# A change to a kernel

A Trainium2 kernel in raw Bass. Each change is traced through the code before it is run; then its result is given, and at the end why.

## The inputs

From the reference program:

~~~python
D_MODEL = 2048
BATCH = 1
SEQ = 256
DEPTH = 1
SGU_WIDTH = D_MODEL // 2
SGU_CHUNK = 128
SGU_GROUPS = 8
SGU_GROUP_DIM = SGU_WIDTH // SGU_GROUPS
HY_WIDTH = D_MODEL // 2
HY_ORDER = 2
HY_SHORT = 3
HY_EMB = 33
HY_BANDS = (HY_EMB - 1) // 2
HY_FILTER_HIDDEN = 64
HY_DIRS = 2
HY_DECAY_TARGET = 1e-2
HY_FAST_DECAY = 0.3
HY_SLOW_DECAY = 1.5
HY_FILTER_INIT_SCALE = 0.05
N_BRANCHES = 2
D_FF = 4 * D_MODEL
IN_WIDTH = 2 * SGU_WIDTH + (HY_ORDER + 1) * HY_WIDTH + N_BRANCHES * D_MODEL
N_MOD = 6
DEEPNORM_ALPHA = (2.0 * DEPTH) ** 0.25
DEEPNORM_BETA = (8.0 * DEPTH) ** -0.25
LN_EPS = 1e-5
DEPTH_2 = 2
PLE_DIM = 256
POOL_EXPAND = 2
E_POOL = POOL_EXPAND * D_MODEL
POOL_WINDOWS = (2, 4, 8, 16)
N_POOL_GROUPS = len(POOL_WINDOWS)
G_POOL = E_POOL // N_POOL_GROUPS
N_HEADS = D_MODEL // 128
Q_RANK = 512
KV_RANK = 512
NOPE_DIM = 128
ROPE_DIM = 64
V_DIM = 128
QK_DIM = NOPE_DIM + ROPE_DIM
E_MLA = N_HEADS * V_DIM
ROPE_THETA = 10000.0
Q_BLOCK = 128
NEG_INF = -1e30
def setup_inputs(seed=0):
    out = dict(first_inputs(seed))
    for name, value in second_inputs(seed + 1).items():
        if name != "x":
            out[name + "_2"] = value
    return out
def setup_inputs(seed=0):
    import zlib
    import numpy as np
    out = dict(_drawn_inputs(seed))
    spreads = {}
    factors = {'b_ada': 4.589,
     'b_in': 8.0,
     'sgu_ln_g': 8.0,
     'sgu_ln_b': 8.0,
     'sgu_b': 8.0,
     'hy_conv_b': 8.0,
     'hy_w1': 5.372,
     'hy_b1': 8.0,
     'hy_w2': 4.528,
     'hy_b2': 8.0,
     'hy_freq': 8.0,
     'hy_w3': 4.513,
     'b_o': 4.278,
     'b_m1': 8.0,
     'b_m2': 3.976,
     'post_norm_2': 2.74,
     'pool_scale_2': 3.306,
     'mla_q_norm_2': 5.577,
     'mla_kv_norm_2': 3.804,
     'ple_norm_2': 23.172}
    for name, (base, spread) in spreads.items():
        noise = np.random.default_rng([zlib.crc32(name.encode()), seed]).standard_normal(out[name].shape)
        drawn = base * np.exp(spread * noise) if base else spread * noise
        out[name] = __import__('jax').numpy.asarray(drawn.astype(out[name].dtype))
    for name, factor in factors.items():
        out[name] = (out[name] * factor).astype(out[name].dtype)
    return out
~~~

## The kernel

This version passes the check below. Parts that the changes do not touch are left out, as marked.

~~~python
from contextlib import ExitStack
import math
import numpy as np
import concourse.bass as bass
from concourse import mybir
from concourse.alu_op_type import AluOpType as ALU
F32 = mybir.dt.float32
F32R = mybir.dt.float32r
I32 = mybir.dt.int32
ACT = mybir.ActivationFunctionType
AX = mybir.AxisListType
ds = bass.ds
P = 128
S = 256
D = 2048
KT = D // P
W1 = D // 2
FF = 4 * D
CH = 512
# ... lines 20 to 38 left out
def tables():
# ... lines 40 to 49 left out
    deltas = np.abs(np.linspace(math.log(1e-2) / 1.5, math.log(1e-2) / 0.3, W1))[None, :]
    window = np.exp(-lin * deltas)
    pool = np.zeros((4, S, S))
    for j, width in enumerate((2, 4, 8, 16)):
# ... lines 54 to 59 left out
        "k_dft": dft.astype(f32), "k_feats": feats.astype(f32), "k_window": window.astype(f32),
        "k_pool": pool.astype(f32), "k_freq": freq.astype(f32), "k_ident": np.eye(P, dtype=f32),
    }
A2 = [("wwa", "wwa")] * 2
W2 = [("ww", "ww")] * 2
# ... lines 65 to 71 stand in the diff
    ("mla_in", 3, W2), ("k_pe", 1, [("w", "")]), ("w_uq", 1, [("w", "")] * 6), ("w_ukv", 1, [("w", "")] * 8),
    ("w_out", 2, W2), ("proj1", 1, [("ww", "")]), ("gate1", 2, W2),
]
class Stage:
    def __init__(self, kinds, first, rounds, chunks):
        self.first, self.rounds, self.chunks = first, rounds, chunks
        self.pattern = "".join(f + r for f, r in chunks)
        self.length = len(self.pattern)
        self.kinds = kinds
        self.size = UNIT
        assert rounds == 1 or self.length % SLOTS == 0
    def _line(self, of, i, at_least=False):
        values = [of(r) for r in range(self.rounds)]
        if isinstance(i, int):
            return values[i]
        slope = of(self.rounds - 1) - of(self.rounds - 2) if self.rounds > 1 else 0
        offset = max(v - slope * r for r, v in enumerate(values) if r)
        assert at_least or all(v == offset + slope * r for r, v in enumerate(values))
        return i * slope + offset
    def load(self, i, j):
        return self._line(lambda r: self.first + r * self.length + j, i)
    def before(self, kind, i, j):
        return self._line(lambda r: self.kinds[:self.first + r * self.length + j].count(kind), i)
    def slot(self, j):
# ... lines 96 to 101 left out
    def half(self, i, j):
        return self._line(lambda r: 2 * self.kinds[:self.first + r * self.length + j].count("w"), i)
    def half_slot(self, j, half):
        return (2 * self.kinds[:self.first + j].count("w") + half) % SLOTS
def stages():
    out, kinds = {}, "".join("".join(f + r for f, r in chunks) * n for _, n, chunks in STREAM)
    first = 0
    for name, rounds, chunks in STREAM:
# ... lines 110 to 113 left out
def rounds(eng, stage, body, last=False):
    n = stage.rounds
    end = n - 1 if last else n
    body(0)
    if end > 1:
        with eng.Fori(1, end) as i:
            body(i)
    if last and n > 1:
        body(n - 1)
def block_kernel(nc, a, out, upto=99, dump=None):
    ctx = ExitStack()
    ST = stages()
# ... lines 126 to 128 left out
    def at(name, kb, shape, dt=F32):
        return nc.alloc_sbuf_tensor_at(name, [P, *shape], dt, offset=16512 + int(kb * KB))
# ... lines 131 to 134 left out
    x_hi = at("x_hi", 80, [KT, S], F32R)
    x_lo = at("x_lo", 96, [KT, S], F32R)
    ya_hi = at("ya_hi", 64, [W1 // P, S], F32R)
    ya_lo = at("ya_lo", 72, [W1 // P, S], F32R)
# ... lines 139 to 152 left out
    vu = at("vu", 140, [2, 2, W1])
    sgu_g = at("sgu_g", 156, [W1])
    sgu_b = at("sgu_b", 160, [W1])
# ... lines 156 to 158 left out
    conv_w = at("conv_w", 172, [4, CH])
    spec = at("spec", 136, [4, CH])
    prod = at("prod", 144, [4, CH])
    part = at("part", 152, [2, CH])
    hy_v = [at(f"hy_v{i}", 156 + 12 * i, [2, CH]) for i in range(2)]
# ... lines 164 to 170 stand in the diff
    mix_b = at("mix_b", 160, [2, CH])
    normed = at("normed", 136, [2, D])
    bias_o = at("bias_o", 128, [D])
    ln_g = at("ln_g", 152, [D])
    ln_b = at("ln_b", 160, [D])
# ... lines 176 to 219 left out
    fm_b = at("fm_b", 203, [P])
    mod = at("mod", 203.5, [6, KT])
# ... lines 222 to 241 left out
    COL = dict(pool_scale=0, q_norm=32, kv_norm=36, sgu_b=40, c=48, ln1_g=64, ln1_b=80, b1=96, b2=97, freq=98)
    ps = ctx.enter_context(nc.psum_tensor("ps", [P, 8, CH], F32))
    fm_ps = [ps[:, 4 + 2 * g:6 + 2 * g, :].rearrange("p a (b s) -> p (a b) s", s=S) for g in range(2)]
# ... lines 245 to 252 left out
    half_used = sem("half_used")
# ... lines 254 to 256 left out
    ada_summed = sem("ada_summed")
    mod_ready = sem("mod_ready")
    pair_empty = sem("pair_empty")
    wide_empty = sem("wide_empty")
    fm_full = sem("fm_full")
    fm_empty = sem("fm_empty")
    fm_hi = sem("fm_hi")
    fm_lo = sem("fm_lo")
# ... lines 265 to 307 left out
    hy_prod = sem("hy_prod")
    hy_i = sem("hy_i")
    hy_gated = sem("hy_gated")
    gate_sig = sem("gate_sig")
    gate_stored = [sem(f"gate_stored{i}") for i in range(2)]
# ... lines 313 to 365 left out
    ADA_ACC = [0, 1, 1, 0, 1, 0]
    ADA_NTH = [1, 1, 2, 2, 3, 3]
    IN_COLS = ([W1, W1 + CH, 0, CH] + [2 * W1 + W1 * part_n + CH * b for b in range(2) for part_n in range(3)] +
               [5 * W1 + CH * n for n in range(8)])
    def chunk_end(st, i, c):
# ... lines 371 to 377 stand in the diff
        eng.wait_ge(semaphore, value)
    WIDE = ("w_o", "m2", "pool_out", "proj0", "gate0", "w_out", "proj1", "gate1")
    def wait_product(eng, st, t):
        if t == 0:
            eng.wait_ge(first_done, 1 + [ST[name] for name in WIDE].index(st))
        else:
            eng.wait_ge(half_used, end(st))
# ... lines 385 to 387 left out
    def _(sync):
        def load(st, i, j, src):
            slot = st.slot(j)
            kind = st.pattern[j]
            used_w, used_a = st.freed("w", i, j) * 2, st.freed("a", i, j)
            if not isinstance(used_w, int) or used_w > 0:
                wait_apart(sync, lo_split, used_w)
            if not isinstance(used_a, int) or used_a > 0:
                wait_apart(sync, ada_added, used_a)
            size = 1
            for n in src.shape[1:]:
                size *= n
            dst = raw[slot][:, 0:size]
            if len(src.shape) == 3:
                dst = dst.rearrange("p (k n) -> p k n", k=src.shape[1])
            sync.dma_start(dst, src).then_inc(raw_full[slot], 16)
        def by_chunk(w, q, col, kts=4, width=CH):
            return w.rearrange("(k p) n -> p k n", p=P)[:, kts * q:kts * (q + 1), ds(col, width)]
        def by_row(w, k):
            return w.rearrange("(k p) n -> p k n", p=P)[:, ds(k, 1), :]
        w_ada = a["w_ada"][0].rearrange("(k p) n -> p k n", p=P)
        def ada(n, block_n):
            col = ADA_COLS[block_n] * D
            return w_ada[:, ds(n, 1), col:col + D]
        def load_bias(n, col):
            slot = n % 2 if isinstance(n, int) else None
            if n >= 2:
                sync.wait_ge(pair_empty, n - 1)
            sync.dma_start(bias_bc[slot][:], a["b_in"][0, col:col + CH].partition_broadcast(P)) \
                .then_inc(bias_full[slot], 16)
        st = ST["ada"]
        for i in range(8):
            for j in range(4):
                load(st, i, j, ada(4 * (i % 4) + j, i // 4))
        w_in = a["w_in"][0]
        chunk = 0
        kk = 0
        for name in ("in_vu", "in_h", "in_h2", "in_g"):
            st = ST[name]
            for i in range(st.rounds):
                w = 0
                for j, kind in enumerate(st.pattern):
                    if kind == "a":
                        load(st, i, j, ada(kk % 16, 2 + kk // 16))
                        kk += 1
                        continue
                    load(st, i, j, by_chunk(w_in, w % 4, IN_COLS[chunk]))
                    if w % 4 == 2:
                        load_bias(chunk, IN_COLS[chunk])
                    w += 1
                    chunk += w % 4 == 0
        if upto < 2:
# ... lines 440 to 460 stand in the diff
            def body(i):
                w = b = 0
                for j, kind in enumerate(st.pattern):
                    if kind == "a":
                        load(st, i, j, ada(i * 4 + b, 5))
                        b += 1
                    else:
                        load(st, i, j, by_chunk(w_m1, w % 4, i * (2 * CH) + (before + w // 4) * CH))
                        w += 1
            if with_ada:
                for i in range(st.rounds):
                    body(i)
            else:
                rounds(sync, st, body)
        m1("m1a", 0, True)
        m1("m1b", 8, False)
        rows(ST["m2"], a["w_m2"][0])
# ... lines 478 to 480 left out
        def chunks(st, w, col):
# ... lines 482 to 486 left out
        st = ST["pool_g"]
        w_group = a["pool_w_group_2"][0].rearrange("g (k p) n -> p g k n", p=P)
        def pool_round(i):
            j = 0
            for c in range(2):
                for q in range(2):
                    src = w_group[:, ds(i, 1), 4 * q:4 * q + 4, c * CH:(c + 1) * CH].rearrange("p g k n -> p (g k) n")
# ... lines 494 to 505 left out
        st = ST["mla_in"]
# ... lines 507 to 528 left out
    def _(pool):
        steps = [0]
        def then(ins):
            steps[0] += 1
            ins.then_inc(g_step, 1)
            pool.wait_ge(g_step, steps[0])
# ... lines 535 to 539 left out
        def start_acc(b):
            buf = acc[ADA_ACC[b]]
            nc.gpsimd.memset(buf[:], 0.0).then_inc(acc_zeroed, 1)
            pool.wait_ge(acc_zeroed, b + 1)
            col = ADA_COLS[b] * D
            pool.dma_start(buf[0:1, :], a["b_ada"][:, col:col + D]).then_inc(acc_ready[ADA_ACC[b]], 16)
# ... lines 546 to 560 left out
        pool.wait_ge(mod_ready, 2)
# ... lines 562 to 578 left out
        pool.wait_ge(fm_full, 4)
        load_conv_w(0)
        for n in range(6):
            if n == 1:
                start_acc(3)
            pool.wait_ge(zh_stored[n % 2], 16 * (n // 2 + 1))
            col = IN_COLS[4 + n] - 2 * W1
# ... lines 586 to 595 stand in the diff
            pool.wait_ge(conv_w_in, 32 * (n + 1))
            pool.wait_ge(conv_loaded, 48 * (n + 1))
            w = [conv_w[:, j:j + 1, :].to_broadcast([P, 2, CH]) for j in range(4)]
            for j in range(3):
                ins = nc.gpsimd.tensor_tensor(conv_in[:, j], conv_in[:, j], w[j], ALU.mult)
            then(ins)
            then(nc.gpsimd.tensor_tensor(conv_in[:, 0], conv_in[:, 0], conv_in[:, 1], ALU.add))
            then(nc.gpsimd.tensor_tensor(conv_in[:, 0], conv_in[:, 0], conv_in[:, 2], ALU.add))
            if n:
                pool.wait_ge(conv_stored, 16 * n)
            nc.gpsimd.tensor_tensor(conv_out[:], conv_in[:, 0], w[3], ALU.add).then_inc(conv_done, 1)
            pool.wait_ge(conv_done, n + 1)
            pool.dma_start(conv_dram[n], conv_out[:].rearrange("p t n -> p (t n)")).then_inc(conv_stored, 16)
            if n < 5:
                load_conv_w(n + 1)
# ... lines 611 to 616 stand in the diff
            pool.wait_ge(hy_gated, n)
            load_skip(n)
            if n == 1:
                pool.wait_ge(conv_stored, 96)
                load_block(4, hy_x[0][:], hy_x_in[0])
            if n == 2:
# ... lines 623 to 644 stand in the diff
        pool.dma_start(ln_g[:], a["ln1_g"][0].partition_broadcast(P)).then_inc(ln_consts, 16)
        pool.dma_start(ln_b[:], a["ln1_b"][0].partition_broadcast(P)).then_inc(ln_consts, 16)
        def pre_add(bias, gate, ready):
            then(nc.gpsimd.tensor_tensor(bias[:], bias[:], gate[:], ALU.mult))
            for t in range(2):
                then(nc.gpsimd.tensor_scalar(res[:, t], res[:, t], ALPHA, 1.0, ALU.mult, ALU.mult))
                nc.gpsimd.tensor_tensor(res[:, t], res[:, t], bias[:], ALU.add).then_inc(pre_ready, 1)
        pool.wait_ge(mod_ready, 4)
# ... lines 653 to 656 left out
        pool.wait_ge(wide_empty, 2)
        start_acc(5)
        for t in range(2):
            pool.wait_ge(normed_ready, t + 1)
            then(nc.gpsimd.tensor_tensor(res[:, t], normed[:, t], ln_g[:], ALU.mult))
            nc.gpsimd.tensor_tensor(res[:, t], res[:, t], ln_b[:], ALU.add).then_inc(x1_ready, 1)
        pool.wait_ge(x1_ready, 2)
        pool.wait_ge(fm_lo, 16)
# ... lines 665 to 668 left out
        pool.wait_ge(fm_lo, 20)
# ... lines 670 to 673 left out
        pool.wait_ge(wide_empty, 4)
# ... lines 675 to 677 left out
        pool.wait_ge(fm_full, 44)
# ... lines 679 to 684 left out
        pool.wait_ge(half_used, ST["w_ukv"].half(0, 7) + 2)
        then(nc.gpsimd.memset(mask[:], 0.0))
        for b in (0, 2):
            nc.gpsimd.affine_select(out=mask[:, b], in_=mask[:, b], compare_op=ALU.is_ge, fill=NEG, base=0,
                                    pattern=[[-1, P]], channel_multiplier=1).then_inc(mask_ready, 1)
# ... lines 690 to 692 left out
        pool.wait_ge(fm_full, 67)
        pool.dma_start(post_g1[:], a["post_norm_2"][1].partition_broadcast(P)).then_inc(post_in[1], 16)
    @block.tensor
    def _(pe):
        mm = nc.tensor.matmul
        def products(st, i, j, half, kt, hi, lo, banks, first, last, tiles=(0, 1)):
            slot = st.half_slot(j, half)
            pe.wait_ge(lo_split, st.half(i, j) + half + 1)
            for c in range(2):
                wh, wl = (w[slot][:, c * CH:(c + 1) * CH] for w in (w_hi, w_lo))
                k = kt + c if isinstance(kt, int) else kt[0]
                start, stop = (first and c == 0, last and c == 1) if isinstance(kt, int) else (first, last)
                for t in tiles:
                    bank = banks(c, t)
                    xh, xl = (x[:, k, t * P:(t + 1) * P] for x in (hi, lo))
                    mm(bank, xh, wl, start=start, stop=False)
                    mm(bank, xh, wh, start=False, stop=False)
                    ins = mm(bank, xl, wh, start=False, stop=stop)
            if 1 in tiles:
                ins.then_inc(half_used, 1)
            elif last and half == 1:
                ins.then_inc(first_done, 1)
        def pair(m):
            return lambda c, t: ps[:, 2 * m + t, :]
        def wide(half):
            return lambda c, t: ps[:, 4 * t + 2 * half + c, :]
        def chunk(st, i, c, m, m_static, hi, lo, kts=KT):
            j = sum(len(f + r) for f, r in st.chunks[:c])
            if not isinstance(m, int) or m >= 2:
                pe.wait_ge(pair_empty, m - 1)
            kt = 0
            for kind in "".join(st.chunks[c]):
                if kind == "w":
                    for half in range(2):
                        products(st, i, j, half, kt, hi, lo, pair(m_static % 2), kt == 0, kt + 2 == kts)
                        kt += 2
                j += 1
        def turn(g, src, q, slot=None):
            slot = g % 2 if slot is None else slot
            if not isinstance(g, int) or g >= 2:
                pe.wait_ge(fm_empty, g - 1)
            for k in range(4):
                for t in range(2):
                    ins = nc.tensor.transpose(fm_ps[slot][:, k, t * P:(t + 1) * P],
                                              src[:, t, (4 * q + k) * P:(4 * q + k + 1) * P], ident[:])
            ins.then_inc(fm_full, 1)
        def wide_products(st, s, hi, lo, kts, jit=False, kt0=0):
            def body(i):
                j = 0
                for c, kinds in enumerate(st.chunks):
                    n = i * len(st.chunks) + c
                    if s is not None:
# ... lines 745 to 757 stand in the diff
            else:
                for i in range(st.rounds):
                    body(i)
        def turn_heads(g, q):
            pe.wait_ge(fm_empty, g - 1)
            for k in range(4):
                for t in range(2):
                    ins = nc.tensor.transpose(fm_ps[g % 2][:, k, t * P:(t + 1) * P],
                                              q_tm[:, t, 4 * q + k, 0:VD], ident[:])
            ins.then_inc(fm_full, 1)
# ... lines 768 to 806 left out
        def ada_sum(b, bank):
            pe.wait_ge(ada_added, 16 * (b + 1))
            for k in range(KT):
                ins = mm(ps[:, bank, k:k + 1], acc[ADA_ACC[b]][:, k * P:(k + 1) * P], ones[:, 0:1],
                         start=True, stop=True)
            ins.then_inc(ada_summed, 1)
# ... lines 813 to 818 left out
        def first_chunk(st, groups, kts=KT):
            for g in range(4):
                pe.wait_ge(fm_lo, groups + g + 1)
# ... lines 822 to 825 left out
        st = ST["in_vu"]
        pe.wait_ge(mod_ready, 2)
# ... lines 828 to 831 left out
        st = ST["in_h"]
# ... lines 833 to 841 left out
        st = ST["in_h2"]
        for c in range(2):
            chunk(st, 0, c, 8 + c, c, x_hi, x_lo)
        pe.wait_ge(sgu_out, 1)
        turn(4, vu[:, 1], 0)
        turn(5, vu[:, 1], 1)
        pe.wait_ge(fm_empty, 5)
        ada_sum(2, 4)
        def forward(n):
            b, o = n // 2, n % 2
            if n == 0:
                pe.wait_ge(mod_ready, 3)
                pe.wait_ge(fm_empty, 6)
            else:
# ... lines 856 to 863 stand in the diff
                        ins = mm(ps[:, 4 + 2 * m + f, :], dft[:, m, t, f * P:(f + 1) * P], hy_v[b][:, t, :],
                                 start=t == 0, stop=t == 1)
            ins.then_inc(hy_f, 1)
        def inverse(n):
            pe.wait_ge(hy_prod, n + 1)
# ... lines 869 to 874 left out
        st = ST["in_g"]
        for n in range(8):
            chunk(st, n // 2, n % 2, 10 + n, n, x_hi, x_lo)
            if n % 2 == 0:
# ... lines 879 to 898 stand in the diff
        pe.wait_ge(mix_ready, 4)
        turn(11, mixed[1], 0)
        pe.wait_ge(pair_empty, 26)
        pe.wait_ge(ada_added, 16 * 4)
# ... lines 903 to 918 stand in the diff
                    n = i * 2 + (before + c)
                    if isinstance(n, int) and n == 0:
                        first_chunk(st, 12)
                    else:
                        chunk(st, i, c, n + 26, c, x_hi, x_lo)
                    if not isinstance(n, int) or n > 0:
                        pe.wait_ge(pair_empty, n + 26)
                        turn(n + 15, ff_stage[1 - c], 0, slot=(1 + c) % 2)
            return body
        rounds(pe, st, m1_round(st, 0))
        rounds(pe, ST["m1b"], m1_round(ST["m1b"], 8))
        pe.wait_ge(pair_empty, 42)
        turn(31, ff_stage[1], 0)
# ... lines 932 to 934 left out
        ins.then_inc(ada_summed, 1)
        pe.wait_ge(g2_ready, 1)
        pe.wait_ge(fm_empty, 32)
# ... lines 938 to 943 left out
        st = ST["pool_u"]
        def pool_turn(g, n_group, c):
            pe.wait_ge(fm_empty, g - 1)
            slot = (g % 2) if isinstance(g, int) else c
# ... lines 948 to 954 left out
            ins.then_inc(fm_full, 1)
# ... lines 956 to 969 left out
        def pool_g_round(i):
            pe.wait_ge(fm_lo, i * 2 + 38)
# ... lines 972 to 985 left out
        pe.wait_ge(fm_empty, 51)
# ... lines 987 to 991 left out
        ins.then_inc(fm_full, 1)
        pe.wait_ge(pair_empty, 66)
        pe.wait_ge(fm_empty, 53)
        wide_products(ST["pool_out"], 45, x_hi, x_lo, E_POOL // P, jit=True)
        pe.wait_ge(wide_empty, 6)
        wide_products(ST["proj0"], None, p_hi, p_lo, 2)
        pe.wait_ge(wide_empty, 7)
# ... lines 999 to 1002 left out
        pe.wait_ge(fm_empty, 57)
# ... lines 1004 to 1006 left out
        pe.wait_ge(wide_empty, 9)
# ... lines 1008 to 1010 left out
        st = ST["mla_in"]
# ... lines 1012 to 1014 left out
        st = ST["k_pe"]
        pe.wait_ge(pair_empty, 71)
        for half in range(2):
            pe.wait_ge(lo_split, st.half(0, 0) + half + 1)
            slot = st.half_slot(0, half)
# ... lines 1020 to 1028 left out
            ins.then_inc(half_used, 1)
# ... lines 1030 to 1032 left out
        for name, which, kts, m in (("w_uq", 0, 6, 73), ("w_ukv", 1, 8, 79)):
            st = ST[name]
            pe.wait_ge(fm_lo, 62 + which)
# ... lines 1036 to 1083 left out
        pe.wait_ge(fm_empty, 63)
# ... lines 1085 to 1101 left out
        pe.wait_ge(fm_empty, 67)
        wide_products(ST["w_out"], 63, x_hi, x_lo, KT)
        pe.wait_ge(wide_empty, 11)
        wide_products(ST["proj1"], None, p_hi, p_lo, 2, kt0=2)
        pe.wait_ge(wide_empty, 12)
# ... lines 1107 to 1110 left out
        pe.wait_ge(fm_empty, 71)
        wide_products(ST["gate1"], 67, x_hi, x_lo, KT)
    @block.scalar
    def _(act):
        steps = [0]
        def then(ins):
            steps[0] += 1
            ins.then_inc(s_step, 1)
            act.wait_ge(s_step, steps[0])
        def round_unit(st, i, j):
            for half in range(2):
                h = st.half(i, j) + half
                if half == 0:
                    act.wait_ge(raw_full[st.slot(j)], st.landed(i, j))
                if not isinstance(h, int) or h >= SLOTS:
                    act.wait_ge(half_used, h - (SLOTS - 1))
# ... lines 1127 to 1129 left out
        def run(st, i, hook, before=None):
            j = 0
            if before and isinstance(i, int) and i == 0:
                before()
            for c, (front, rest) in enumerate(st.chunks):
                for n, kind in enumerate(front + rest):
                    if n == len(front):
                        hook(i, c)
                    if kind == "w":
                        round_unit(st, i, j)
                    j += 1
                if not rest:
                    hook(i, c)
        def no(i, c):
            pass
        def group(g, s, hi, read):
            group_read(g, s, read)
            group_round(g, s, hi)
        def group_read(g, s, read):
            y = y_fm[s % 2]
# ... lines 1150 to 1156 stand in the diff
                for k in range(4):
                    ins = read(k, y[:, k], ps_g[:, k])
            ins.then_inc(fm_empty, 1)
        def group_round(g, s, hi):
            act.wait_ge(fm_empty, g + 1)
            nc.scalar.copy(hi, y_fm[s % 2][:]).then_inc(fm_hi, 1)
# ... lines 1163 to 1169 left out
        def rows(name):
            return a[name].rearrange("a (k p) -> (a k) p", p=P)
        vectors = [
            (ident[:], a["k_ident"]), (rows_a[0:64, :], rows("b_m1")), (rows_a[64:96, :], rows("pre_norm_2")),
            (rows_a[96:128, :], rows("ple_norm_2")), (pos_i[0:2, :], rows("positions_2")),
            (rows_b[0:32, :], rows("pool_scale_2")), (rows_b[32:36, :], rows("mla_q_norm_2")),
# ... lines 1176 to 1189 left out
        for dst, src in vectors:
            act.dma_start(dst, src).then_inc(vectors_in, 16)
        for n, (dst, src) in enumerate(matrices):
            act.dma_start(dst, src).then_inc(hidden_in if n < 4 else matrices_in, 16)
        act.wait_ge(vectors_out, 1)
        nc.scalar.activation(sig_c[:], fm_b[:, COL["c"]:COL["c"] + KT], ACT.Sigmoid).then_inc(c_sig, 1)
# ... lines 1196 to 1213 left out
        act.wait_ge(mod_ready, 2)
# ... lines 1215 to 1220 left out
        st = ST["in_vu"]
# ... lines 1222 to 1237 left out
        st = ST["in_h"]
# ... lines 1239 to 1241 left out
        def gate(n):
            act.wait_ge(pair_empty, 10 + n + 1)
            nc.scalar.activation(gate_out[n % 2][:], gate_out[n % 2][:], ACT.Sigmoid).then_inc(gate_sig, 1)
            act.wait_ge(gate_sig, n + 1)
            act.dma_start(gate_dram[:, n * CH:(n + 1) * CH].rearrange("(t p) n -> p t n", p=P), gate_out[n % 2][:]) \
                .then_inc(gate_stored[n % 2], 16)
        def in_g(i, c):
# ... lines 1249 to 1251 left out
                for q in range(2):
                    group_read(4 + q, 4 + q, None)
            else:
                gate(n - 1)
            if n == 3:
# ... lines 1257 to 1275 stand in the diff
        run(st, 1, no)
        sums = [0]
        def root(t, src):
            sums[0] += 1
            nc.scalar.activation(normed[:, t], src, ACT.Square, accum_out=ss[:, t, 0:1]).then_inc(squares, 1)
# ... lines 1281 to 1295 left out
        def relu2(n, c):
            wait_apart(act, fm_full, n + 17)
# ... lines 1298 to 1300 left out
            ins.then_inc(fm_empty, 1)
            wait_apart(act, fm_empty, n + 17)
# ... lines 1303 to 1314 left out
        def jit(src, n, c):
            nc.scalar.copy(x_hi[:, 4 * c:4 * c + 4], src[:, ds(n * 4, 4)]).then_inc(fm_hi, 1)
# ... lines 1317 to 1327 left out
        def pool_copy(n, c):
            wait_apart(act, fm_full, n + 37)
            nc.scalar.copy(pooled[:, ds(n * 4, 4)], fm_ps[c]).then_inc(fm_empty, 1)
# ... lines 1331 to 1343 left out
        def pool_sigmoid(i, c):
            n = i * 2 + c
            act.wait_ge(half_used, chunk_end(ST["pool_g"], i, 2 * c + 1))
# ... lines 1347 to 1349 left out
        def pool_scaled(i, c):
            n = i * 2 + c
            act.wait_ge(fm_full, n + 45)
            wait_apart(act, fm_lo, i * 2 + 38)
# ... lines 1354 to 1356 left out
            ins.then_inc(fm_empty, 1)
        def pool_g_hook(i, c):
# ... lines 1359 to 1371 left out
            if c == 3 and not (isinstance(i, int) and i == 3):
                wait_apart(act, half_used, chunk_end(ST["pool_g"], i, 2))
# ... lines 1374 to 1403 left out
        def mla_sigmoid(n):
            act.wait_ge(half_used, chunk_end(ST["mla_in"], n // 2, n % 2))
# ... lines 1406 to 1488 left out
    def _(dve):
        steps = [0]
        tt, tsc, stt = nc.vector.tensor_tensor, nc.vector.tensor_scalar, nc.vector.scalar_tensor_tensor
        def then(ins):
            steps[0] += 1
            ins.then_inc(v_step, 1)
            dve.wait_ge(v_step, steps[0])
        def rest_unit(st, i, j):
            for half in range(2):
                dve.wait_ge(hi_split, st.half(i, j) + half + 1)
                n = st.size // 2
                slot = st.half_slot(j, half)
                tt(w_lo[slot][:, 0:n], raw[st.slot(j)][:, half * n:(half + 1) * n],
                   w_hi[slot][:, 0:n].bitcast(F32), ALU.subtract).then_inc(lo_split, 1)
        def add_ada(st, i, j, block_n, kk):
            dve.wait_ge(raw_full[st.slot(j)], st.landed(i, j))
# ... lines 1505 to 1510 left out
            stt(out=buf[:], in0=raw[st.slot(j)][:], scalar=cond[:, ds(kk, 1)], in1=buf[:], op0=ALU.mult,
                op1=ALU.add).then_inc(ada_added, 1)
        def run(st, i, hook, ada=None, before=None):
            j = n_a = 0
            if before and isinstance(i, int) and i == 0:
                before()
            for c, (front, rest) in enumerate(st.chunks):
                for n, kind in enumerate(front + rest):
                    if n == len(front):
                        hook(i, c)
                    if kind == "w":
                        rest_unit(st, i, j)
                    else:
                        block_n, kk = ada(i, n_a)
                        add_ada(st, i, j, block_n, kk)
                        n_a += 1
                    j += 1
                if not rest:
                    hook(i, c)
        def no(i, c):
            pass
        def group_rest(s, hi, lo):
            dve.wait_ge(fm_hi, s + 1)
            tt(lo, y_fm[s % 2][:], hi.bitcast(F32), ALU.subtract).then_inc(fm_lo, 1)
# ... lines 1535 to 1539 left out
        nc.vector.tensor_copy(fm_b[:], ps[:, 4, P:2 * P]).then_inc(vectors_out, 1)
# ... lines 1541 to 1555 left out
        def filters(it):
# ... lines 1557 to 1562 left out
            tt(h_bwd[:], ps[:, 6:8, :], win, ALU.mult).then_inc(filt_win, 1)
# ... lines 1564 to 1569 left out
        st = ST["ada"]
# ... lines 1571 to 1577 left out
        dve.wait_ge(ada_summed, 1)
        nc.vector.tensor_copy(mod[:, 0], ps[:, 0, 0:KT]).then_inc(mod_ready, 1)
        dve.wait_ge(ada_summed, 2)
        tsc(mod[:, 1], ps[:, 1, 0:KT], 1.0, None, ALU.add).then_inc(mod_ready, 1)
        for q in range(4):
            group_rest(q, x_hi[:, 4 * q:4 * q + 4, :], x_lo[:, 4 * q:4 * q + 4, :])
        def out_of_pair(st, i, c, m, out_):
            dve.wait_ge(half_used, chunk_end(st, i, c))
            dve.wait_ge(bias_full[m % 2], 16 * (m // 2 + 1))
            bias = bias_bc[m % 2][:].unsqueeze(1).to_broadcast([P, 2, CH])
            tt(out_, ps[:, 2 * (m % 2):2 * (m % 2) + 2, :], bias, ALU.add).then_inc(pair_empty, 1)
# ... lines 1589 to 1595 left out
        def gate_out_(n):
            if n >= 2:
                dve.wait_ge(gate_stored[n % 2], 16 * (n // 2))
            out_of_pair(ST["in_g"], n // 2, n % 2, 10 + n, gate_out[n % 2][:])
        st = ST["in_vu"]
# ... lines 1601 to 1608 left out
        def sgu_norm():
# ... lines 1610 to 1612 left out
            tsc(rstd[:, 0], mv[:, :, 1], LN_EPS, None, ALU.add).then_inc(var_ready, 1)
        def sgu_norm2():
# ... lines 1615 to 1617 left out
            for t in range(2):
# ... lines 1619 to 1621 left out
                tt(v, v, sgu_b[:], ALU.add).then_inc(vn_ready, 1)
# ... lines 1623 to 1632 left out
        st = ST["in_h"]
# ... lines 1634 to 1649 left out
        def multiply(n):
# ... lines 1651 to 1659 left out
            tt(o_im, o_im, part[:], ALU.add).then_inc(hy_prod, 1)
        def regate(n):
# ... lines 1662 to 1664 left out
            y = hy_v[n // 2][:]
            then(tt(y, y, skip[:].unsqueeze(1).to_broadcast([P, 2, CH]), ALU.mult))
            then(tt(y, y, ps[:, 4:6, :], ALU.add))
            tt(y, y, hy_x[n % 2][:], ALU.mult).then_inc(hy_gated, 1)
        def in_g(i, c):
            n = 2 * i + c
            if n == 0:
                zh_out_(5)
                dve.wait_ge(ada_summed, 3)
                nc.vector.tensor_copy(mod[:, 2], ps[:, 4, 0:KT]).then_inc(mod_ready, 1)
            else:
                gate_out_(n - 1)
            if n % 2:
                multiply(n // 2)
            elif n:
                regate(n // 2 - 1)
# ... lines 1681 to 1700 stand in the diff
                if i >= 2:
                    dve.wait_ge(fm_full, 8 + i - 1)
                tt(mixed[n][:], banks, gate_in[n][:, 0], ALU.mult).then_inc(pair_empty, 1)
            else:
# ... lines 1705 to 1719 stand in the diff
                mix_out(3, 1)
                group_rest(10, x_hi[:, 8:12, :], x_lo[:, 8:12, :])
# ... lines 1722 to 1733 stand in the diff
                wait_product(dve, st, t)
                tt(tmp[:, t], wide_bank(t), acc[0][:], ALU.mult).then_inc(wide_empty, 1)
                dve.wait_ge(wide_empty, n + t + 1)
                then(tt(res[:, t], res[:, t], tmp[:, t], ALU.add))
                for k in range(D // CH):
# ... lines 1739 to 1741 left out
        def normalized(n, t, to):
            dve.wait_ge(std_ready, n + t + 2)
            then(nc.vector.reciprocal(rstd[:, 1, t:t + 1], rstd[:, 0, t:t + 1]))
            return tsc(to, res[:, t], mv[:, t, 0:1], rstd[:, 1, t:t + 1], ALU.subtract, ALU.mult)
        def four_rests(g):
            for q in range(4):
                group_rest(g + q, x_hi[:, 4 * q:4 * q + 4, :], x_lo[:, 4 * q:4 * q + 4, :])
        def copy_pair(st, i, c, slot, to, free=None):
            dve.wait_ge(half_used, chunk_end(st, i, c))
            if free is not None:
                dve.wait_ge(fm_full, free)
            nc.vector.tensor_copy(to, ps[:, 2 * slot:2 * slot + 2, :]).then_inc(pair_empty, 1)
        def m1_out(st, i, c, n):
# ... lines 1755 to 1761 stand in the diff
                    m1_out(st, i, 0, i * 2 + base)
                elif not isinstance(i, int) or i:
                    m1_out(st, i - 1, 1, i * 2 + (base - 1))
                elif base:
                    m1_out(ST["m1a"], 3, 1, 7)
                else:
                    four_rests(12)
# ... lines 1769 to 1774 stand in the diff
                                             first_norm))
        rounds(dve, ST["m1b"], lambda i: run(ST["m1b"], i, m1_hook(ST["m1b"], 8)))
        def jit_rest(s, src, n, c):
            dve.wait_ge(fm_hi, n + (s + 1))
            tt(x_lo[:, 4 * c:4 * c + 4], src[:, ds(n * 4, 4)], x_hi[:, 4 * c:4 * c + 4].bitcast(F32),
               ALU.subtract).then_inc(fm_lo, 1)
        def m2_hook(i, c):
            if isinstance(i, int) and i == 0 and c == 0:
                m1_out(ST["m1b"], 3, 1, 15)
                jit_rest(16, ff, 0, 0)
                dve.wait_ge(ada_summed, 6)
# ... lines 1786 to 1788 left out
        rounds(dve, ST["m2"], lambda i: run(ST["m2"], i, m2_hook), last=True)
# ... lines 1790 to 1797 left out
        def norm_res():
            for t in range(2):
                tsc(normed[:, t], res[:, t], inv_rms(t), None, ALU.mult).then_inc(normed_ready, 1)
# ... lines 1801 to 1808 left out
        def second_norm():
            branch_out(ST["m2"], 2)
            dve.wait_ge(ln2_in, 32)
            for t in range(2):
                then(normalized(2, t, tmp[:, t]))
                then(tt(tmp[:, t], tmp[:, t], ln2_g[:], ALU.mult))
                tt(res[:, t], tmp[:, t], ln2_b[:], ALU.add).then_inc(res_ready, 1)
            norm_res()
        rounds(dve, ST["pool_u"], lambda i: run(ST["pool_u"], i, pool_u_hook, before=second_norm))
        def jit_group_rest(i):
            for c in range(2):
                dve.wait_ge(fm_hi, i * 2 + (37 + c))
                tt(g_lo[:, 4 * c:4 * c + 4], pooled[:, ds(i * 8 + 4 * c, 4)], g_hi[:, 4 * c:4 * c + 4].bitcast(F32),
                   ALU.subtract).then_inc(fm_lo, 1)
        def pool_product(i, c):
# ... lines 1824 to 1826 left out
            if not isinstance(n, int) or n >= 2:
                dve.wait_ge(fm_full, n + 43)
            tt(pool_stage[c][:], ps[:, 2:4, :], gate, ALU.mult).then_inc(pair_empty, 1)
            dve.wait_ge(pair_empty, i * 4 + (52 + 2 * c))
            tt(pool_stage[c][:], pool_stage[c][:], group_out[:], ALU.mult).then_inc(product_ready, 1)
        def pool_g_hook(i, c):
# ... lines 1833 to 1840 left out
            if c == 1:
                if first:
                    dve.wait_ge(fm_full, 44)
# ... lines 1844 to 1859 left out
        wide = [4]
        def wide_read(ins):
            wide[0] += 1
            ins.then_inc(wide_empty, 1)
# ... lines 1864 to 1867 left out
        def mixer_out(layer, gain, proj_st):
            mixer_scaled(layer, gain, 1)
            for t in range(2):
                dve.wait_ge(wide_empty, wide[0] - 1 + t)
                tt(res[:, t], res[:, t], tmp[:, t], ALU.add).then_inc(res_ready, 1)
# ... lines 1873 to 1875 left out
        def gate_out_wide(n):
            for t in range(2):
                dve.wait_ge(gate_read, n + t + 1)
                if t == 0:
                    dve.wait_ge(wide_empty, wide[0])
                wide_read(tt(proj[:, t], proj[:, t], tmp[:, t], ALU.mult))
                dve.wait_ge(wide_empty, wide[0])
                tt(res[:, t], res[:, t], proj[:, t], ALU.add).then_inc(res_ready, 1)
# ... lines 1884 to 1934 left out
        def w_uq_hook(i, c):
            if c == 0:
                dve.wait_ge(half_used, end(ST["k_pe"]))
# ... lines 1938 to 1943 left out
        def w_ukv_hook(i, c):
            if c == 0:
                latent_out(ST["w_uq"], 5, 78, q_flat)
                for slot in mla_gate_stored:
                    dve.wait_ge(slot, 32)
# ... lines 1949 to 1965 left out
        def head_scores(h):
# ... lines 1967 to 1974 left out
            tsc(sm_max[:, h % 4], sm_max[:, h % 4], -1.0, None, ALU.mult).then_inc(score_ready, 1)
# ... lines 1976 to 2021 left out
~~~

## The check

Each version is built for the chip and then run in the instruction-level simulator with its race detector on. The run must end, and the outputs must be finite and agree with the reference within bounds. A version can fail by a data race, a semaphore race, a deadlock, NaN or inf, wrong values, a read of memory that it has not written, or a refusal by the build. The simulator fills memory that was never written with NaN and refuses most reads of bytes that still belong to an earlier tile. The race detector takes semaphore waits and drains, with what follows from them, as order. Queue order serves between TensorE's matmuls and transposes, except in the row-tile case below; on another engine it does not order a compute instruction's write after an earlier compute instruction's read, whatever the distance. It also counts as data races, when nothing orders them, two engines on one PSUM bank and 32-partition quadrant, reads included; two matmuls from different row tiles of one tiling mode into one bank and quadrant; and two Pool instructions in which different Q7 cores both read or both write the same 16 partitions, the cores being counted from each operand's start partition. A wait on an engine's compute instruction covers its earlier compute instructions. Most reads of SBUF or PSUM bytes last written under another tensor's name are refused, padding included.

## Change 1, to the kernel above

~~~diff
--- before.py
+++ after.py
@@ -65,7 +65,7 @@
 STREAM = [
     ("ada", 8, [("aaaa", "")]),
     ("in_vu", 2, A2), ("in_h", 2, A2), ("in_h2", 1, W2), ("in_g", 4, A2),
-    ("mix", 4, [("wa", "wa")] * 2), ("w_o", 2, W2),
+    ("mix", 1, [("w", "wa")] * 8), ("w_o", 2, A2),
     ("m1a", 4, [("ww", "awwa")] * 2), ("m1b", 4, W2), ("m2", 8, W2),
     ("pool_u", 4, W2), ("pool_g", 4, [("w", "w"), ("ww", "ww")] * 2), ("pool_out", 4, W2),
     ("proj0", 1, [("ww", "")]), ("gate0", 2, W2),
@@ -164,7 +164,7 @@
     hy_x = [at(f"hy_x{i}", 160 + 4 * i, [2, CH]) for i in range(2)]
     yb_hi = at("yb_hi", 172, [W1 // P, S], F32R)
     yb_lo = at("yb_lo", 180, [W1 // P, S], F32R)
-    gate_out = [at(f"gate_out{i}", 120 + 4 * i, [2, CH]) for i in range(2)]
+    gate_out = [at(f"gate_out{i}", 180 + 4 * i, [2, CH]) for i in range(2)]
     skip = at("skip", 188, [CH])
     gate_in = [at(f"gate_in{i}", 136 + 8 * i, [2, 2, CH]) for i in range(2)]
     mixed = [at(f"mixed{i}", 152 + 4 * i, [2, CH]) for i in range(2)]
@@ -371,7 +371,7 @@
         pattern = "".join(f + r for f, r in st.chunks[:c + 1])
         return st.half(i, pattern.rindex("w")) + 2
     def end(st):
-        return st.half(st.rounds - 1, st.length - 1) + 2
+        return chunk_end(st, st.rounds - 1, len(st.chunks) - 1)
     def wait_apart(eng, semaphore, value):
         if not isinstance(value, int):
             eng.wait_ge(ones_set, 4)
@@ -440,21 +440,27 @@
             dump(sync, env)
             return
         st = ST["mix"]
-        def mix_round(i):
-            w = b = 0
+        w = b = 0
+        for j, kind in enumerate(st.pattern):
+            if kind == "a":
+                load(st, 0, j, ada(b, 4))
+                b += 1
+            else:
+                src = a["w_branch_a"][0] if w % 4 < 2 else a["w_branch_b"][0]
+                load(st, 0, j, by_chunk(src, w % 2, w // 4 * CH))
+                w += 1
+        def rows(st, w):
+            rounds(sync, st, lambda i: [load(st, i, j, by_row(w, i * st.length + j)) for j in range(st.length)])
+        st = ST["w_o"]
+        w = 0
+        for i in range(2):
             for j, kind in enumerate(st.pattern):
                 if kind == "a":
-                    load(st, i, j, ada(i * 4 + b, 4))
+                    load(st, i, j, ada(b, 4))
                     b += 1
                 else:
-                    src = a["w_branch_a"][0] if w < 2 else a["w_branch_b"][0]
-                    load(st, i, j, by_chunk(src, w % 2, i * CH))
+                    load(st, i, j, by_row(a["w_o"][0], w))
                     w += 1
-        for i in range(4):
-            mix_round(i)
-        def rows(st, w):
-            rounds(sync, st, lambda i: [load(st, i, j, by_row(w, i * st.length + j)) for j in range(st.length)])
-        rows(ST["w_o"], a["w_o"][0])
         w_m1 = a["w_m1"][0]
         def m1(name, before, with_ada):
             st = ST[name]
@@ -586,10 +592,11 @@
             for j in range(3):
                 pool.dma_start(conv_in[:, j], zh_dram[j:j + S, col:col + CH].rearrange("(t p) n -> p t n", p=P)) \
                     .then_inc(conv_loaded, 16)
-            if n == 4:
+            if n == 3:
                 pool.wait_ge(vn_ready, 2)
                 load_block(0, hy_v[0][:], hy_v_in)
                 load_block(1, hy_x[0][:], hy_x_in[0])
+            if n == 4:
                 pool.wait_ge(fm_full, 6)
                 load_spec(0)
                 load_skip(0)
@@ -611,6 +618,8 @@
             if n == 4:
                 load_block(2, hy_x[1][:], hy_x_in[1])
         load_block(3, hy_v[1][:], hy_v_in)
+        pool.wait_ge(mod_ready, 3)
+        start_acc(4)
         for n in range(1, 4):
             pool.wait_ge(hy_prod, n)
             load_spec(n)
@@ -623,22 +632,21 @@
                 load_block(5, hy_x[1][:], hy_x_in[1])
         if upto < 2:
             return
-        pool.wait_ge(hy_gated, 4)
-        pool.wait_ge(fm_full, 8)
         for i in range(4):
             if i >= 2:
                 pool.wait_ge(mix_ready, i - 1)
-            if i == 0:
+            if i < 2:
+                pool.wait_ge(hy_prod if i == 0 else hy_gated, 4)
+                pool.wait_ge(gate_stored[i], 48)
+            if i == 2:
                 for g in range(2):
                     pool.wait_ge(gate_stored[g], 64)
             for g in range(2):
                 pool.dma_start(gate_in[i % 2][:, g],
                                gate_dram[:, g * D + i * CH:g * D + (i + 1) * CH].rearrange("(t p) n -> p t n", p=P)) \
                     .then_inc(gate_loaded[i % 2], 16)
-            if i == 0:
-                start_acc(4)
         pool.dma_start(bias_o[:], a["b_o"][0].partition_broadcast(P)).then_inc(bias_o_in, 16)
-        pool.wait_ge(half_used, ST["mix"].half(3, 7) )
+        pool.wait_ge(half_used, end(ST["mix"]))
         pool.dma_start(res[:], a["x"][0].rearrange("(t p) n -> p t n", p=P)).then_inc(x_again, 16)
         pool.wait_ge(fm_full, 12)
         pool.wait_ge(mix_ready, 4)
@@ -745,13 +753,15 @@
                         pe.wait_ge(fm_lo, n + s + 1)
                     ends = isinstance(i, int) and i == st.rounds - 1 and c == len(st.chunks) - 1
                     kinds = "".join(kinds)
-                    for q, tiles in ([(q, (0, 1)) for q in range(len(kinds) - 2 * ends)] +
-                                     [(len(kinds) - 2 + q, (t,)) for t in range(2) for q in range(2 * ends)]):
+                    loads = [q for q, kind in enumerate(kinds) if kind == "w"]
+                    whole = len(loads) - 2 * ends
+                    for q, tiles in ([(q, (0, 1)) for q in range(whole)] +
+                                     [(q, (t,)) for t in range(2) for q in range(whole, len(loads))]):
                         kt = 4 * (c % 2) + q if jit else kt0 + 4 * n + q
                         for half in range(2):
-                            products(st, i, j + q, half, [kt], hi, lo, wide(half),
+                            products(st, i, j + loads[q], half, [kt], hi, lo, wide(half),
                                      isinstance(i, int) and i == 0 and j + q == 0,
-                                     ends and q == len(kinds) - 1, tiles)
+                                     ends and q == len(loads) - 1, tiles)
                     j += len(kinds)
             if jit:
                 rounds(pe, st, body, last=True)
@@ -856,8 +866,6 @@
                 pe.wait_ge(hy_gated, n)
             if o == 0:
                 pe.wait_ge(hy_v_in, 16 * (b + 1))
-            if n == 2:
-                pe.wait_ge(fm_empty, 7)
             for m in range(2):
                 for f in range(2):
                     for t in range(2):
@@ -879,20 +887,18 @@
                 forward(n // 2)
             else:
                 inverse(n // 2)
-            if n == 3:
-                pe.wait_ge(hy_gated, 2)
-                turn(6, hy_v[0], 0)
-        pe.wait_ge(hy_gated, 4)
-        turn(7, hy_v[1], 0)
+        turn(6, hy_v[0], 0, slot=1)
         if upto < 2:
             return
         st = ST["mix"]
-        pe.wait_ge(fm_lo, 8)
-        def mix_round(i):
-            chunk(st, i, 0, i * 2 + 18, 0, ya_hi, ya_lo, W1 // P)
-            chunk(st, i, 1, i * 2 + 19, 1, yb_hi, yb_lo, W1 // P)
+        pe.wait_ge(fm_lo, 6)
         for i in range(4):
-            mix_round(i)
+            chunk(st, 0, 2 * i, i * 2 + 18, 0, ya_hi, ya_lo, W1 // P)
+            if i == 0:
+                pe.wait_ge(hy_gated, 4)
+                turn(7, hy_v[1], 0, slot=0)
+                pe.wait_ge(fm_lo, 8)
+            chunk(st, 0, 2 * i + 1, i * 2 + 19, 1, yb_hi, yb_lo, W1 // P)
             if i:
                 pe.wait_ge(mix_ready, i)
                 turn(8 + i - 1, mixed[(i - 1) % 2], 0)
@@ -903,16 +909,17 @@
         for n in range(4):
             ins = mm(ps[:, n, :], ones_m[:], acc[0][:, n * CH:(n + 1) * CH], start=True, stop=True)
         ins.then_inc(ada_summed, 1)
-        pe.wait_ge(fm_empty, 11)
-        ada_sum(4, 4)
         st = ST["w_o"]
-        pe.wait_ge(mod_ready, 5)
+        pe.wait_ge(mod_ready, 4)
         pe.wait_ge(fm_empty, 12)
         wide_products(st, 8, x_hi, x_lo, KT)
+        pe.wait_ge(wide_empty, 1)
+        ada_sum(4, 3)
         pe.wait_ge(normed_ready, 2)
         for q in range(4):
             turn(12 + q, normed, q)
         st = ST["m1a"]
+        pe.wait_ge(mod_ready, 5)
         def m1_round(st, before):
             def body(i):
                 for c in range(2):
@@ -1150,7 +1157,7 @@
             act.wait_ge(fm_full, g + 1)
             if s >= 2:
                 act.wait_ge(fm_lo, s - 1)
-            ps_g = fm_ps[g % 2]
+            ps_g = fm_ps[1 - g % 2 if g in (6, 7) else g % 2]
             if read is None:
                 ins = nc.scalar.copy(y[:], ps_g)
             else:
@@ -1257,19 +1264,19 @@
                 act.wait_ge(conv_stored, 96)
                 for q in range(2):
                     group_round(4 + q, 4 + q, ya_hi[:, 4 * q:4 * q + 4, :])
-            if n == 5:
-                group(6, 6, yb_hi[:, 0:4, :], None)
         st = ST["in_g"]
         for i in range(4):
             run(st, i, in_g)
         gate(7)
-        group(7, 7, yb_hi[:, 4:8, :], None)
         if upto < 2:
             return
-        st = ST["mix"]
-        for i in range(4):
-            run(st, i, lambda i, c: group(8 + i - 2, 8 + i - 2, x_hi[:, 4 * (i - 2):4 * (i - 1), :], None)
-                if c == 0 and i >= 2 else None)
+        def mix_hook(_, c):
+            if c < 2:
+                group(6 + c, 6 + c, yb_hi[:, 4 * c:4 * c + 4, :], None)
+            elif c % 2 == 0 and c >= 4:
+                i = c // 2 - 2
+                group(8 + i, 8 + i, x_hi[:, 4 * i:4 * i + 4, :], None)
+        run(ST["mix"], 0, mix_hook)
         st = ST["w_o"]
         run(st, 0, lambda i, c: [group(g, g, x_hi[:, 4 * (g - 8):4 * (g - 7), :], None) for g in (10, 11)]
             if c == 0 else None)
@@ -1681,20 +1688,17 @@
             if n == 3:
                 for q in range(2):
                     group_rest(4 + q, ya_hi[:, 4 * q:4 * q + 4, :], ya_lo[:, 4 * q:4 * q + 4, :])
-            if n == 5:
-                group_rest(6, yb_hi[:, 0:4, :], yb_lo[:, 0:4, :])
         st = ST["in_g"]
         for i in range(4):
             run(st, i, in_g, lambda i, n: (3, 4 * i + n))
         gate_out_(7)
         regate(3)
-        group_rest(7, yb_hi[:, 4:8, :], yb_lo[:, 4:8, :])
         if upto < 2:
             return
         st = ST["mix"]
         def mix_out(i, branch):
             n = i % 2
-            dve.wait_ge(half_used, chunk_end(ST["mix"], i, branch))
+            dve.wait_ge(half_used, chunk_end(ST["mix"], 0, 2 * i + branch))
             banks = ps[:, 2 * branch:2 * branch + 2, :]
             if branch == 0:
                 dve.wait_ge(gate_loaded[n], 32 * (i // 2 + 1))
@@ -1705,15 +1709,18 @@
                 tt(mix_b[:], banks, gate_in[n][:, 1], ALU.mult).then_inc(pair_empty, 1)
                 dve.wait_ge(pair_empty, 18 + 2 * i + 2)
                 tt(mixed[n][:], mixed[n][:], mix_b[:], ALU.add).then_inc(mix_ready, 1)
-        def mix_hook(i, c):
+        def mix_hook(_, n):
+            i, c = n // 2, n % 2
+            if n < 2:
+                dve.wait_ge(gate_stored[n], 64)
+                group_rest(6 + n, yb_hi[:, 4 * n:4 * n + 4, :], yb_lo[:, 4 * n:4 * n + 4, :])
             if c == 1:
                 mix_out(i, 0)
             elif i:
                 mix_out(i - 1, 1)
                 if i >= 2:
                     group_rest(8 + i - 2, x_hi[:, 4 * (i - 2):4 * (i - 1), :], x_lo[:, 4 * (i - 2):4 * (i - 1), :])
-        for i in range(4):
-            run(st, i, mix_hook, lambda i, n: (4, 4 * i + n))
+        run(ST["mix"], 0, mix_hook, lambda i, n: (4, n))
         def w_o_hook(i, c):
             n = 2 * i + c
             if n == 0:
@@ -1722,12 +1729,6 @@
                 group_rest(11, x_hi[:, 12:16, :], x_lo[:, 12:16, :])
                 dve.wait_ge(ada_summed, 4)
                 nc.vector.tensor_copy(acc[0][:], wide_bank(0)).then_inc(mod_ready, 1)
-                dve.wait_ge(ada_summed, 5)
-                tsc(mod[:, 3], ps[:, 4, 0:KT], 1.0, None, ALU.add).then_inc(mod_ready, 1)
-                dve.wait_ge(mod_ready, 5)
-                tt(mod[:, 4], mod[:, 3], fm_b[:, COL["ln1_g"]:COL["ln1_g"] + KT], ALU.mult)
-                then(tt(mod[:, 5], mod[:, 3], fm_b[:, COL["ln1_b"]:COL["ln1_b"] + KT], ALU.mult))
-                then(tt(mod[:, 5], mod[:, 5], mod[:, 2], ALU.add))
         def branch_out(st, n):
             dve.wait_ge(pre_ready, n + 2)
             for t in range(2):
@@ -1755,7 +1756,7 @@
             copy_pair(st, i, c, c, ff_stage[c][:], n + 15 if not isinstance(n, int) or n >= 2 else None)
         st = ST["w_o"]
         for i in range(2):
-            run(st, i, w_o_hook)
+            run(st, i, w_o_hook, lambda i, n: (4, 8 + 4 * i + n))
         def m1_hook(st, base):
             def hook(i, c):
                 if c:
@@ -1769,6 +1770,12 @@
             return hook
         def first_norm():
             branch_out(ST["w_o"], 0)
+            dve.wait_ge(ada_summed, 5)
+            tsc(mod[:, 3], ps[:, 3, 0:KT], 1.0, None, ALU.add).then_inc(mod_ready, 1)
+            dve.wait_ge(mod_ready, 5)
+            tt(mod[:, 4], mod[:, 3], fm_b[:, COL["ln1_g"]:COL["ln1_g"] + KT], ALU.mult)
+            then(tt(mod[:, 5], mod[:, 3], fm_b[:, COL["ln1_b"]:COL["ln1_b"] + KT], ALU.mult))
+            then(tt(mod[:, 5], mod[:, 5], mod[:, 2], ALU.add))
             for t in range(2):
                 normalized(0, t, normed[:, t]).then_inc(normed_ready, 1)
         rounds(dve, ST["m1a"], lambda i: run(ST["m1a"], i, m1_hook(ST["m1a"], 0), lambda i, n: (5, i * 4 + n),
~~~

### Trace

1. Hunks in order.
- STREAM: `mix` becomes one round of 8 × `("w","wa")`; `w_o` becomes `A2`.
- `gate_out` moves from 120/124 to 180/184 KB.
- `end` goes through `chunk_end`.
- sync: the `mix` and `w_o` loads are rewritten.
- pool: hy_v/hy_x loads at n==3, `start_acc(4)` earlier, new gate_in waits, `end(mix)` before `res`.
- PE: `wide_products` skips "a"; turns 6 and 7 swap fm slots; a wait in `forward` goes; `ada_sum(4, 3)` follows w_o.
- scalar: `ps_g` swap; groups 6 and 7 move into mix.
- vector: group_rest 6 and 7, the mix hook, the ada indices and the mod[3..5] work move.

2. Stream counts. Old mix held 16 w and 16 a; new mix holds 16 w and 8 a in 24 units, and w_o holds 16 w and 8 a. Sync gives `ada(b, 4)` b=0..7 in mix, then 8..15, because `b` is not reset. DVE uses `(4, n)` for 0..7, then `8 + 4*i + n`, n=0..3, i=0,1. These agree. For weights, `w // 4 * CH` and `w % 4 < 2` give chunk c=w//2 the branch c%2 and column block c//2, matching PE's `chunk(st, 0, 2*i)` and `2*i+1`. A2 already runs over two rounds as in_vu, so its length meets the assert.

3. `wide_products` on "wwawwa": loads=[0,1,3,4]. For i=1, c=1, whole=2, so q=0,1 run both tiles and then q=2,3 run for t=0 and again for t=1. kt=4n+q reaches 15. start falls at i=0, j=0, q=0; stop at q=3. Pure-w patterns give loads=0..len-1, as before. `end(w_o)` must skip the trailing "a"; `rindex("w")` does so.

4. Does gate_out at 180–188 collide? yb_lo is [8,256] fp32, 8 KiB at 180, so its two halves are exactly gate_out0 and gate_out1. DVE waits `gate_stored[n] >= 64` before `group_rest(6 + n)`, which is the fourth and last store of each parity. conv_w ends at 180 and skip starts at 188. The lines placing conv_in, conv_out and other tenants are left out; `act.wait_ge(conv_stored, 96)` before writing ya_hi suits conv buffers at 64–80. Nothing printed conflicts.

5. start_acc(4) zeroes acc[1] after `mod_ready, 3`, hence after ada_sum(2) has read it. If acc[1] shares 120–128, gate_out no longer lives there. acc_zeroed reaches 5 in order, since start_acc(3) ran at n==1. DVE signals mod_ready 3 at in_g n=0, before it needs anything from the later pool loop, so no cycle forms.

6. hy_v[0] (156) and hy_x[0] (160) load at n==3 over sgu_g and sgu_b. `vn_ready, 2` follows both reads. conv_dram[0] and [1] have landed: iteration 2 waited `conv_stored >= 32` with only two stores issued.

7. gate_in at pool i=0 waits hy_prod 4 and gate_stored[0] 48. gate_in[0] covers spec, last read by multiply(3) before hy_prod 4. Columns n=0 and 4 are the first and third even stores. Can gate 6 help reach 48? No: `gate_out_(6)` waits gate_stored[0] >= 48 before refilling, so its store is issued afterwards. i=1 covers prod (144), read by inverse(3); hy_gated 4 comes after regate(3) used that result. Columns 1 and 5 need 48 of parity 1. i=2 waits 64 on both.

8. Swapped turns. Turn 6 writes fm slot 1, banks 6–7. Its own wait is only fm_empty 5, while group 5 used that slot. forward(0) already waited fm_empty 6. multiply(3) read banks 6–7 before hy_prod 4, awaited in inverse(3). The removed `hy_gated, 2` is covered by forward(3)'s `hy_gated, 3`. Turn 7 writes banks 4–5 after hy_gated 4, so regate(3) has read them. ACT reads `fm_ps[1]` for g=6 and `fm_ps[0]` for g=7, matching.

9. Turn 8 returns to slot 0 with `fm_empty >= 7`, which no longer covers group 7 there. Is group 7's read still open? PE waited `fm_lo, 8` at i=0; that rest waits fm_hi 8, whose copy waits fm_empty 8. Closed. Turn 9 uses slot 1, last read as group 6, also covered. The fm_empty 7 wait dropped from forward(2) guarded a turn that has moved.

10. Deadlock over chunk 1: PE runs turn 6, chunk 0, turn 7, then waits fm_lo 8. ACT hook 0 needs fm_full 7, given before chunk 0; it then rounds chunk 0's second unit. Chunk 1's first unit reuses half slots freed by chunk 0, and hook 1 takes group 7 after turn 7. DVE hook 1 rests group 7 before `mix_out(0, 0)`. No cycle. A middle trip: group 8 at ACT c=4 needs turn 8, after chunk 3 and mix_ready 1, which DVE supplies at n=2. Last: group 11 is in w_o's first hook, after mix_ready 4.

11. Reused mix bytes: mixed[1] (156) covers hy_v[0]; mix_out(1,0) waits half_used of chunk 2, after turn 6. mix_b (160) covers hy_x[0]; chunk 1's half_used follows hy_gated 4. mixed[0] covers part, whose users precede hy_prod 4.

12. w_o start: mod_ready 4 covers the DVE copy of banks 0–3, and fm_empty 12 the reads of banks 4–7. `ada_sum(4, 3)` writes bank 3 after wide_empty 1, the read of wide_bank(0), and ada_added 80, which DVE reaches before first_norm. Concurrent DVE reads of wide_bank(1) are in banks 4–7. DVE then takes ada_summed 5 and reads bank 3; PE waits mod_ready 5 before m1a can overwrite it.

13. Could ACT read mod[4] or mod[5] too soon? The m1a input groups need turns 12–15, behind normed_ready 2, which DVE issues after the mod work. Pool's start_acc(5) zeroes acc[0] only after wide_empty 2.

14. The riskiest new access is turn 8's write to banks 4–5 after group 7, closed by `pe.wait_ge(fm_lo, 8)`; the gate_out/yb_lo overlay is closed by `gate_stored[n], 64`. No printed line gives a fault. What remains is unseen earlier tenants of 180–188 KB. The forecast is that the version passes.

Verdict before the run: it passes the check (chance of passing: 80 in 100).

### Result

The version passed the check.

## Why change 1 passed

A near version deadlocked:

~~~text
DeadlockException: Deadlock detected!
simulate(): machine quiescent with 18 timeline(s) still parked — deadlock:
  core 0 I-12881: parked on SemWait { wait: SyncWait { sync_type: semaphore, id: 148, ant_name: Some("var_ready"), wait_mode: sem_ge_imm, wait_value: Some(3), wait_reg: None }, receive_overhead_ns: 8 }
  core 0 I-16326: parked on SemWait { wait: SyncWait { sync_type: semaphore, id: 107, ant_name: Some("half_used"), wait_mode: sem_ge_imm, wait_value: Some(210), wait_reg: None }, receive_overhead_ns: 7 }
[cut]
~~~

From that version to this one:

~~~diff
--- before.py
+++ after.py
@@ -372,5 +372,5 @@
         return st.half(i, pattern.rindex("w")) + 2
     def end(st):
-        return st.half(st.rounds - 1, st.length - 1) + 2
+        return chunk_end(st, st.rounds - 1, len(st.chunks) - 1)
     def wait_apart(eng, semaphore, value):
         if not isinstance(value, int):
~~~

The easiest place to break was `end(st)`, because this change makes `w_o` an `A2` stage and its last unit is now an "a". `half_used` counts only weight halves. The old form, `st.half(st.rounds - 1, st.length - 1) + 2`, assumes that the last unit is a "w"; after a trailing "a" it asks for two halves too many. The new form goes through `chunk_end`, whose `rindex("w")` finds the last weight unit.

Count of w units through `w_o`: 16 + 16 + 8 + 32 + 16 + 16 = 104, so 208 halves. The old form gives 210, exactly the value in the near version's message.

The cycle follows from the code. In `branch_out`, the wait for t=1 is `eng.wait_ge(half_used, end(st))`, and only `m1a` products could raise the count past 208. PE stops before `m1a` at `pe.wait_ge(normed_ready, 2)`, which DVE signals after both tiles. The message's other wait, `var_ready` 3, is likely ScalarE waiting for the statistics of t=1.

`end(ST["mix"])` under the old form is 178 instead of 176, and the near version ran with it. `w_o`'s own products reach 178 without needing `res`, so that wait is only late: DVE comes to the wait for 210 only after `pre_ready` 2, which the pool signals after passing it. The rule comes from the code.

On a chip. No chip run of this version is shown, and a pass in the simulator leaves that open.

The trace in hindsight. The forecast was right. Step 3 decided it: "`end(w_o)` must skip the trailing "a"; `rindex("w")` does so." That is the line whose lack deadlocked the near version, though the step gave neither 208 against 210 nor the cycle through `normed_ready`, and step 14 ranked other accesses as riskiest. 

Steps 4 and 14 rested on left-out lines for earlier tenants of 180 to 188 KB and the conv buffers, and step 5 guessed that acc[1] lies at 120 to 128. The pass settles these doubts for the simulator only.

To carry over. When a stage's unit pattern is changed so that it ends in a unit that does not advance a counted semaphore, recompute every wait derived from its last index and compare it with the increments issued before the waiting engine's consumer blocks.
